# A change to a kernel

A Trainium2 kernel in raw Bass. Each change is traced through the code before it is run; then its result is given, and at the end why.

## The inputs

From the reference program:

~~~python
D_MODEL = 1024
BATCH = 1
SEQ = 256
DEPTH = 1
MIX_WIDTH = D_MODEL
CONV_WIDTH = MIX_WIDTH // 2
FFT_WIDTH = MIX_WIDTH - CONV_WIDTH
GROUP_DIM = 64
CONV_HEADS = CONV_WIDTH // GROUP_DIM
FFT_GROUPS = FFT_WIDTH // GROUP_DIM
IN_PROJ_WIDTH = 3 * CONV_WIDTH + FFT_WIDTH
CONV_K = 3
MEM_LEN = 256
XATTN_HEADS = 4
XATTN_HEAD_DIM = D_MODEL // XATTN_HEADS
N_EXPERTS = 32
TOP_K = 4
D_EXPERT = D_MODEL
SWIGLU_LIMIT = 7.0
SWIGLU_ALPHA = 1.702
ROW_BLOCK = 128
EPS = 1e-5
DEPTH_2 = 4
N_MIXERS = 3
ROPE_THETA = 500000.0
EPS_2 = 1e-6
Q_BLOCK = 128
MASK_VALUE = -1e30
A_HEADS = 8
A_HEAD_DIM = D_MODEL // A_HEADS // 2
A_V_DIM = 2 * A_HEAD_DIM
A_ROT = A_HEAD_DIM // 4
B_HEADS = 16
B_Q_RANK = 384
B_KV_RANK = 256
B_NOPE = 64
B_ROPE = 32
B_V = 64
C_GROUPS = ((128, 1), (512, 4), (2048, 16))
C_HEADS = 16
C_HEAD_DIM = 64
C_ROT = C_HEAD_DIM // 4
C_BLOCK = 64
FFN_DIM = -(-8 * D_MODEL // (3 * 256)) * 256
N_A = (DEPTH_2 + 2) // 3
N_B = (DEPTH_2 + 1) // 3
N_C = DEPTH_2 // 3
def setup_inputs(seed=0):
    out = dict(first_inputs(seed))
    for name, value in second_inputs(seed + 1).items():
        if name != "x":
            out[name + "_2"] = value
    return out
def setup_inputs(seed=0):
    import zlib
    import numpy as np
    out = dict(_drawn_inputs(seed))
    spreads = {}
    factors = {'norm_xattn': 8.0,
     'b_gate_up': 3.304,
     'b_down': 2.682,
     'final_norm_2': 2.829,
     'a_lambda_q2_2': 3.265,
     'a_subln_2': 3.262,
     'b_q_norm_2': 8.0,
     'b_kv_norm_2': 8.0}
    for name, (base, spread) in spreads.items():
        noise = np.random.default_rng([zlib.crc32(name.encode()), seed]).standard_normal(out[name].shape)
        drawn = base * np.exp(spread * noise) if base else spread * noise
        out[name] = jnp.asarray(drawn.astype(out[name].dtype))
    for name, factor in factors.items():
        out[name] = (out[name] * factor).astype(out[name].dtype)
    return out
~~~

## The kernel

This version passes the check below. Parts that the changes do not touch are left out, as marked.

~~~python
import math
import numpy as np
import concourse.bass as bass
from concourse import mybir
from contextlib import ExitStack
F32 = mybir.dt.float32
F32R = mybir.dt.float32r
I32 = mybir.dt.int32
ALU = mybir.AluOpType
ACT = mybir.ActivationFunctionType
AX = mybir.AxisListType
D = 1024
# ... lines 13 to 18 left out
GROUP = 64
E = 32
TOP = 4
CAP = 64
LEVELS = S // CAP
ITEMS = E + 16
FB = 22
EPS1, EPS2 = 1e-5, 1e-6
LIMIT, ALPHA = 7.0, 1.702
R = 4
SR = 2
UW = 2048
MSLOTS = 12
MASKED = -1e30
CONST = {}
def const_table():
    cols = []
    def put(name, a):
        a = np.asarray(a, np.float64).reshape(P, -1)
        CONST[name] = (sum(c.shape[1] for c in cols), a.shape[1])
        cols.append(a)
    put("ones", np.ones((P, P)))
    put("ident", np.eye(P))
    put("before", np.triu(np.ones((P, P)), 1))
    put("slot", np.tile(np.arange(CAP), (P, 2)))
# ... lines 44 to 51 stand in the diff
    near = np.abs(q - k) <= 64
    for name, ok in (("mask0", near), ("mask1", (q - k) % 4 == 0), ("mask2", (q - k) % 16 == 0)):
        m = np.where(ok, 0.0, MASKED * 8.0)
        put(name, m.reshape(NT, P, S).transpose(1, 0, 2) if name == "mask0" else m[0:P])
    return np.concatenate(cols, 1).astype(np.float32)
def dft_table():
    t = np.arange(S)
    ang = 2 * np.pi * ((t[:, None] * t[None, :]) % S) / S
    cs = np.concatenate([np.cos(ang), np.sin(ang)], 1) / math.sqrt(S)
    seq = cs.reshape(NT, P, 2 * S).transpose(1, 0, 2).reshape(P, -1)
    c = np.arange(GROUP)
    ang = 2 * np.pi * ((c[:, None] * c[None, :]) % GROUP) / GROUP
    two = np.eye(P // GROUP)
    own = [np.kron(two, f) / math.sqrt(GROUP) for f in (np.cos(ang), -np.sin(ang))]
    return np.concatenate([seq, *own], 1).astype(np.float32)
def rotation(head, at, r):
    m = np.zeros((head, head))
    for i in range(r):
# ... lines 70 to 82 stand in the diff
DFT = dft_table()
PARAM_SIZES = [
    ("norm_mix", 8), ("norm_mem", 8), ("norm_xattn", 8), ("norm_ffn", 8), ("norm_final", 8),
    ("g_conv", 4), ("g_fft", 4), ("conv_w", 12), ("attn", 32), ("ffn", 32), ("final2", 8),
    ("q_norm", 3), ("kv_norm", 2), ("subln", 2), ("b_router", 64), ("lam", 8 * 64),
]
PARAM = {}
_at = 0
for _n, _w in PARAM_SIZES:
    PARAM[_n] = _at
    _at += _w
NPARAM = _at
PRE = {"w_in": 0, "w_k": 8, "w_v": 12, "w_out": 16, "w_q": 20, "w_o": 24}
N_PRE = 28
POST = {}
_at = 0
LAYER_UNITS = {"a_qkv": 12, "a_o": 4, "b_a": 3, "b_q": 6, "b_k": 4, "b_v": 4, "b_o": 4, "c_qkv": 36, "c_o": 4}
LAYERS = [["a_qkv", "a_o"], ["b_a", "b_q", "b_k", "b_v", "b_o"], ["c_qkv", "c_o"], ["a_qkv", "a_o"]]
FFN_UNITS = FB + FB // 2
for _l, _names in enumerate(LAYERS):
    for _n in _names:
        POST[_n, _l] = _at
        _at += LAYER_UNITS[_n]
    POST["ffn", _l] = _at
    _at += FFN_UNITS
N_POST = _at
def program(nc, x, mem, consts, dft, params, pre, post, router, bgu, bdown, wgu, wdn, out):
    ctx = ExitStack()
    with ctx:
        def sb(name, shape, dt=F32):
            return ctx.enter_context(nc.sbuf_tensor(name, shape, dt))
        def sem(name):
            return ctx.enter_context(nc.semaphore(name))
# ... lines 116 to 141 left out
        bank = [ctx.enter_context(nc.psum_tensor(f"bank{b}", [P, 512], F32)) for b in range(8)]
        def c(name):
            a, n = CONST[name]
            return con[:, a:a + n]
        def g(name, k=0):
            return par[:, PARAM[name] + k:PARAM[name] + k + 1]
        def blocks(a, w=S):
            return a.rearrange("p (b n) -> p b n", n=w)
        def f32(a):
            return a.bitcast(F32)
        def area(at, n):
            return big[:, at * 256:(at + n) * 256]
        ones, ident = c("ones"), c("ident")
        s_x, s_mem, s_const = sem("x_loaded"), sem("mem_loaded"), sem("const_loaded")
        s_eps = sem("eps_set")
        pre_in = [sem(f"pre_in{i}") for i in range(R)]
        pre_done, pre_hi, pre_lo = sem("pre_unit_done"), sem("pre_unit_rounded"), sem("pre_unit_split")
        moe_in = [sem(f"moe_in{i}") for i in range(MSLOTS)]
        moe_used = sem("moe_unit_used")
        post_in = [sem(f"post_in{i}") for i in range(R)]
        post_done, post_hi, post_lo = sem("post_unit_done"), sem("post_unit_rounded"), sem("post_unit_split")
        s_nhi, s_nlo = sem("norm_rounded"), sem("norm_split")
        s_osp = sem("att_out_rounded")
        s_evac = sem("tile_evacuated")
        s_xadd = sem("residual_added")
        s_sq, s_sum, s_root, s_rstd, s_norm = (sem(n) for n in ("norm_squared", "norm_summed", "norm_root", "norm_rstd", "norm_ready"))
        s_hhi, s_hlo, s_hsq, s_hss, s_hsum, s_hroot, s_hrstd = (sem("hand_" + n) for n in ("rounded", "split", "squared", "reduced", "summed", "root", "rstd"))
        s_fg, s_full, s_fb = sem("ffn_gate_scaled"), sem("ffn_hidden"), sem("ffn_bank_done")
# ... lines 170 to 175 stand in the diff
        s_sig = sem("ffn_sigmoid")
        s_out = sem("out_written")
        block = ctx.enter_context(nc.Block())
        class Phase:
            def __init__(self, arrived, hi, lo, done, n):
                self.arrived, self.hi, self.lo, self.done, self.n = arrived, hi, lo, done, n
                self.width = {}
            def cols(self, u):
                return self.width.get(u, UW)
        PRE_PH = Phase(pre_in, pre_hi, pre_lo, pre_done, N_PRE)
        POST_PH = Phase(post_in, post_hi, post_lo, post_done, N_POST)
        for l_, names_ in enumerate(LAYERS):
            for n_ in names_:
                kc_ = {"b_q": 3, "b_k": 2, "b_v": 2}.get(n_, KB)
                for u_ in range(LAYER_UNITS[n_]):
                    POST_PH.width[POST[n_, l_] + u_] = kc_ * 256
        def split_act(act, ph, u, i=0, per=0):
            if u >= ph.n:
                return
            w = ph.cols(u)
            act.wait_ge(ph.arrived[u % R], 16 * (u // R + 1) + i * (16 * per // R))
# ... lines 197 to 218 left out
        def add_norm(name, src, dst, gain, n, eps, src_wait, dst_wait):
# ... lines 220 to 222 left out
            if isinstance(dst, tuple):
                dst, lo = dst
            split_base = sum(len(j["src"]) for j in NORMS if j["lo"] is not None)
            NORMS.append(dict(name=name, src=src, dst=dst, lo=lo, split_base=split_base, gain=gain, n=n, eps=eps, src_wait=src_wait, dst_wait=dst_wait, hands=hands))
            return len(NORMS) - 1
        def norm_ready(eng, j, k=None):
            n = len(NORMS[j]["src"]) if k is None else k + 1
            if NORMS[j]["lo"] is not None:
# ... lines 231 to 233 left out
        def norm_act(act, j):
# ... lines 235 to 239 left out
            if m["hands"]:
                act.wait_ge(s_hss, m["hands"])
# ... lines 242 to 248 left out
            if m["lo"] is not None:
# ... lines 250 to 262 left out
        def norm_dve(dve, j):
# ... lines 264 to 266 left out
            split = m["lo"] is not None
# ... lines 268 to 272 left out
            for k, a in enumerate(m["src"]):
                m["src_wait"](dve, k)
                dve.scalar_tensor_tensor(out[k], a, g(m["gain"][0], m["gain"][1] + k), rstd[:, :], ALU.mult, ALU.mult).then_inc(s_norm, 1)
# ... lines 276 to 279 left out
        class Link:
            n = 0
            def __call__(self, ins, dve):
                ins.then_inc(s_link, 1)
                self.n += 1
                dve.wait_ge(s_link, self.n)
# ... lines 286 to 297 left out
        def project_first(pe, ph, u, t, kind, src, hand):
# ... lines 299 to 302 left out
            for k in range(KB):
                xh, xl = src[k]
                pe.wait_ge(s_hhi, KB * hand.j + k + 1)
                for h in range(2):
                    cs = slice(h * P, (h + 1) * P)
                    oh = o[:, h * S:(h + 1) * S]
                    first = k == 0 and h == 0
                    if kind == "T":
                        pe.matmul(oh, wh[:, k, cs], xh, start=first, stop=False, skip_group_check=True)
                        pe.matmul(oh, wl[:, k, cs], xh, start=False, stop=False, skip_group_check=True)
                    else:
                        pe.matmul(oh, xh[:, cs], wh[:, k, :], start=first, stop=False, skip_group_check=True)
                        pe.matmul(oh, xh[:, cs], wl[:, k, :], start=False, stop=False, skip_group_check=True)
                pe.wait_ge(s_hlo, KB * hand.j + k + 1)
                for h in range(2):
                    cs = slice(h * P, (h + 1) * P)
                    oh = o[:, h * S:(h + 1) * S]
                    if kind == "T":
# ... lines 321 to 324 left out
        def project(pe, ph, u, t, kind, src, kc=KB, i=0, per=0, tper=None, between=None):
            wait_unit(pe, ph, u, i, per)
            tile_free(pe, t, i, per if tper is None else tper)
            wh, wl = (w_[:, u % SR, 0:kc * 256].rearrange("p (k n) -> p k n", k=kc) for w_ in (w_hi, w_lo))
            o = tile_bank(t)
            for h in range(2):
                if h and between is not None:
                    between(pe)
                if kind == "T":
# ... lines 334 to 337 left out
        class Hand:
            def __init__(self, gain, eps, ready, free=None, src=None):
# ... lines 340 to 343 left out
                self.splits = sum(len(m["src"]) for m in NORMS if m["lo"] is not None)
# ... lines 345 to 350 left out
            def square(self, act, i):
                if i == 0:
# ... lines 353 to 356 left out
                    if self.j:
                        act.wait_ge(s_hss, self.j)
                act.activation(sq[:, 2 * i:2 * i + 2, :], self.src[:, 2 * i:2 * i + 2, :], ACT.Square).then_inc(s_hsq, 1)
            def lo(self, dve, i):
                self.ready(dve, i)
                for k in (2 * i, 2 * i + 1):
                    dve.wait_ge(s_hhi, KB * self.j + k + 1)
                    dve.scalar_tensor_tensor(hl[:, k, :], self.src[:, k, :], g(self.gain[0], self.gain[1] + k), f32(ht[:, k, :]), ALU.mult, ALU.subtract).then_inc(s_hlo, 1)
            def reduce(self, dve):
# ... lines 366 to 368 left out
                dve.tensor_reduce(ssq[:, :], sq.rearrange("p k n -> p n k"), AX.X, ALU.add).then_inc(s_hss, 1)
            def total(self, pe):
                pe.wait_ge(s_hss, self.j + 1)
# ... lines 372 to 402 left out
                    h.lo(dve, i)
            stage(act=act_, dve=dve_)
        def tile_done(eng, ph, u, i=0, per=0):
            eng.wait_ge(ph.done, u + 1 + i * per)
        his = [ht[:, k, :] for k in range(KB)]
        los = [hl[:, k, :] for k in range(KB)]
        hts = list(zip(his, los))
        xts = [xt[:, k, :] for k in range(KB)]
        z = [area(k, 1) for k in range(12)]
        u_tok = area(12, 4).rearrange("p (t n) -> p t n", t=NT)
        pq = area(16, 8).rearrange("p (b n) -> p b n", n=2 * S)
        yf = [area(24 + k, 1) for k in range(CB)]
        yc = [area(28 + k, 1) for k in range(CB)]
        cv = big[:, 32 * 256:32 * 256 + CB * (S + 2)].rearrange("p (b n) -> p b n", n=S + 2)
        dft_s = area(64, 5)
        dft_seq = dft_s[:, 0:1024].rearrange("p (t n) -> p t n", t=NT)
        mt = [area(40 + k, 1) for k in range(KB)]
        kx = [area(48 + k, 1) for k in range(KB)]
        vx = area(56, 8).rearrange("p (t n) -> p t n", t=NT)
        qx = [area(64 + k, 1) for k in range(KB)]
        memt = blocks(area(40, 8))
# ... lines 424 to 429 stand in the diff
            return [(a[0][:, k, :], a[1][:, k, :]) for k in range(KB)]
        xadds = [0]
        STAGES = []
        def stage(pe=None, act=None, dve=None, sp=None):
            STAGES.append(dict(pe=pe, act=act, dve=dve, sp=sp))
        def loads(ph, dram, u0, n, width=UW):
            def run(sp):
                for u in range(u0, u0 + n):
                    if u >= R:
                        sp.wait_ge(ph.lo, u - R + 1)
                    sp.dma_start(ring[:, u % R, 0:width], dram[u, :, 0:width]).then_inc(ph.arrived[u % R], 16)
            return run
        def splits_act(ph, u0, n):
            def run(act):
                for u in range(u0, u0 + n):
                    split_act(act, ph, u + SR)
            return run
        def copy_stage(name, ph, dram, u0, kinds, src, src_ready, dests, kc=KB, hand=None):
            n = len(kinds)
            t0 = add_tiles(name, n)
            def pe_(pe):
                if hand is None:
                    src_ready(pe)
                for i in range(n):
                    if hand is not None and i == 0:
                        project_first(pe, ph, u0, t0, kinds[0], src, hand)
                    else:
                        project(pe, ph, u0 + i, t0 + i, kinds[i], src, kc, between=hand.total if hand is not None and i == 1 else None)
            def act_(act):
                for i in range(n):
                    split_act(act, ph, u0 + i + SR)
                    if hand is not None and i == 0:
                        hand.root(act)
            def dve_(dve):
                if hand is not None:
                    hand.reduce(dve)
                for i in range(n):
                    split_dve(dve, ph, u0 + i + SR)
                    if hand is not None and i == 0:
# ... lines 469 to 471 left out
                    if scale[0] is None:
                        dve.tensor_copy(dests[i], tb[:, :].rearrange("p (a n) -> p a n", a=2)).then_inc(s_evac, 1)
                    elif kinds[i] == "T":
                        dve.tensor_tensor(dests[i], tb[:, :].rearrange("p (a n) -> p a n", a=2), rows2, ALU.mult).then_inc(s_evac, 1)
                    else:
                        dve.tensor_scalar(dests[i][:, 0, :], tb[:, 0:S], column(0), None, ALU.mult)
                        dve.tensor_scalar(dests[i][:, 1, :], tb[:, S:2 * S], column(1), None, ALU.mult).then_inc(s_evac, 1)
            scale = [hand or (True if src_ready == "scaled" else None)]
            if src_ready == "scaled":
                src_ready = none
            stage(pe=pe_, dve=dve_, act=act_, sp=loads(ph, dram, u0, n, kc * 256))
            return t0 + n
        def resid_stage(name, ph, dram, u0, src, src_ready, gain=None, eps=None):
# ... lines 485 to 488 left out
            def pe_(pe):
                src_ready(pe)
                for i in range(4):
                    project(pe, ph, u0 + i, t0 + i, "T", src)
# ... lines 493 to 524 left out
        def none(*a):
# ... lines 526 to 528 left out
        def attention(name, heads, groups, twins, q, k, v, pv_parts, o_dst, scale, ready, masks=None, coef=None, o_free=None):
# ... lines 530 to 604 left out
            def maxes(dve, h):
# ... lines 606 to 622 left out
                dve.tensor_scalar(sm[:, m:m + 2 * twins], sm[:, m:m + 2 * twins], -scale, None, ALU.mult).then_inc(s_max, 1)
# ... lines 624 to 634 left out
            def norms(dve, h):
# ... lines 636 to 638 left out
                if twins == 2:
                    link(dve.tensor_scalar(sm[:, r + 2:r + 4], sm[:, r + 2:r + 4], coef, None, ALU.mult), dve)
                    for t in range(NT):
                        ins = dve.tensor_scalar(pr(h, 1)[:, t, :], pr(h, 1)[:, t, :], sm[:, r + 2 + t:r + 3 + t], None, ALU.mult)
                    link(ins, dve)
                    for t in range(NT):
                        ins = dve.scalar_tensor_tensor(pr(h)[:, t, :], pr(h)[:, t, :], sm[:, r + t:r + t + 1], pr(h, 1)[:, t, :], ALU.mult, ALU.add)
                else:
                    for t in range(NT):
                        ins = dve.tensor_scalar(pr(h)[:, t, :], pr(h)[:, t, :], sm[:, r + t:r + t + 1], None, ALU.mult)
# ... lines 649 to 656 left out
            def outs(dve, n):
                if o_free is not None and n == 0:
# ... lines 659 to 665 left out
                if isinstance(o_dst(n), tuple):
# ... lines 667 to 672 left out
                    dve.tensor_copy(o_dst(n), src).then_inc(s_o, 1)
            def dve_(dve):
                maxes(dve, 0)
                for h in range(heads):
                    if h + 1 < heads:
                        maxes(dve, h + 1)
                    norms(dve, h)
                    if h >= 1:
                        if not pairs:
                            outs(dve, h - 1)
                        elif h % 2 == 0:
                            outs(dve, h // 2 - 1)
                outs(dve, heads // 2 - 1 if pairs else heads - 1)
            def act_(act):
                exps(act, 0)
                for h in range(heads):
                    if h + 1 < heads:
                        exps(act, h + 1)
                    turned(act, h)
            stage(pe=pe_, act=act_, dve=dve_)
# ... lines 693 to 698 stand in the diff
            r0 = rope_count[0]
# ... lines 700 to 705 stand in the diff
                return sum(1 for x_ in spec[:l] if x_[1])
            turned_at = [l for l in range(n) if spec[l][1]]
            def wait_two_before(eng, l, i):
                a = index(l)
                if a >= 2:
                    eng.wait_ge(s_evac, t0 + turned_at[a - 2] + 1 + i * n)
                elif r0 or times > 1 or t0:
                    eng.wait_ge(s_evac, t0 + i * n)
            def place(l, i):
                kind, turned_, at, _ = spec[l]
                if kind == "T":
                    a = big[:, at * 256:at * 256 + 512] if isinstance(i, int) else big[:, bass.ds(i * (step * 256) + at * 256, 512)]
                    return a.rearrange("p (a n) -> p a n", a=2)
                m, o = at
                if isinstance(i, int):
                    a = big[:, m * 256:m * 256 + 2048]
                else:
# ... lines 723 to 728 stand in the diff
                pe.matmul(bank[1 + r % 2][:, :], R_, raw[:, r % 2, :], start=True, stop=True).then_inc(s_rot, 1)
            def body_pe(pe, i):
                for l in range(n):
                    if hand is not None and isinstance(i, int) and l == 0:
                        project_first(pe, ph, u0, t0, spec[0][0], src, hand)
                        continue
                    project(pe, ph, u0 + l, t0 + l, spec[l][0], src, kc, i, n, between=hand.total if hand is not None and isinstance(i, int) and l == 1 else None)
                    if l >= 1 and spec[l - 1][1]:
                        rot_one(pe, l - 1, i)
                if spec[n - 1][1]:
                    rot_one(pe, n - 1, i)
            def body_act(act, i):
                for l in range(n):
                    split_act(act, ph, u0 + l + SR, i, n)
                    if hand is not None and isinstance(i, int) and l == 1:
                        hand.root(act)
                    if l not in turned_at:
                        continue
                    r = r0 + index(l)
# ... lines 748 to 758 stand in the diff
                    if not (first and l == 1):
                        split_dve(dve, ph, u0 + l + SR, i, n)
                    if first and l == 0:
# ... lines 762 to 769 stand in the diff
                            dve.tensor_copy(place(l, i), b2).then_inc(s_evac, 1)
                        else:
                            dve.tensor_scalar(place(l, i)[:, 0, :], tb[:, 0:S], column(0), None, ALU.mult)
                            dve.tensor_scalar(place(l, i)[:, 1, :], tb[:, S:2 * S], column(1), None, ALU.mult).then_inc(s_evac, 1)
                        continue
                    r = r0 + index(l)
# ... lines 776 to 783 stand in the diff
            def pe_(pe):
                if hand is None:
                    src_ready(pe)
                body_pe(pe, 0)
                if times > 1:
                    with pe.Fori(1, times) as i:
                        body_pe(pe, i)
            def act_(act):
                body_act(act, 0)
                if times > 1:
                    with act.Fori(1, times) as i:
                        body_act(act, i)
            def dve_(dve):
                base = link.n
                body_dve(dve, 0, base, 0)
                if times > 1:
                    with dve.Fori(1, times) as i:
                        body_dve(dve, i, base, i * per_r)
                link.n = base + per_r * times
            def sp_(sp):
                if times == 1:
                    return loads(ph, dram, u0, n, kc * 256)(sp)
                with sp.Fori(0, times) as i:
# ... lines 807 to 811 left out
            return t0 + n * times
# ... lines 813 to 818 left out
        def ffn_stage(l, hand, gain, eps):
            u0 = POST["ffn", l]
# ... lines 821 to 834 left out
            def out_unit(pe, j, i=0):
                u = ou(j)
                last = j == FB // 2 - 1
                wait_unit(pe, POST_PH, u, i, UP)
# ... lines 839 to 851 left out
            def step_pe(pe, j, i=0):
                for u, q, o in in_order(j):
                    if o is not None:
                        out_unit(pe, o, i)
                    elif q == 0:
                        project_first(pe, POST_PH, u, t0, "T", hts, hand)
                    else:
                        project(pe, POST_PH, u, t0 + q, "T", hts, KB, i, UP, TP, between=hand.total if q == 1 else None)
            def each(eng, step):
                for j in (0, 1):
                    step(eng, j, 0)
                with eng.Fori(0, LOOPS) as i:
                    for j in range(2, 2 + JL):
                        step(eng, j, i)
                step(eng, FB // 2 - 1, 0)
# ... lines 867 to 879 left out
            def step_act(act, j, i):
                if j == 0:
                    split_act(act, POST_PH, gu(0) + SR)
                    hand.root(act)
                    split_act(act, POST_PH, gu(1) + SR)
# ... lines 885 to 889 left out
                for u, q, o in in_order(j):
                    if o is None:
                        sigmoid(act, q, i)
                    split_act(act, POST_PH, u + SR, i, UP)
                    if o is None:
                        round_hidden(act, q, i)
            def act_(act):
# ... lines 897 to 900 left out
                split_act(act, POST_PH, ou(FB // 2 - 1) + SR)
# ... lines 902 to 904 left out
            def scale_gate(dve, q, i):
# ... lines 906 to 909 left out
                dve.tensor_tensor(gsc[:, q % 2, :], tb[:, 0:S], rows, ALU.mult).then_inc(s_fg, 1)
                dve.wait_ge(s_fg, g0 + q + 1 + i * TP)
                dve.tensor_tensor(gup[:, q % 2, :], gsc[:, q % 2, :], tb[:, S:2 * S], ALU.mult)
            def hidden(dve, q, i, base):
                k = base + q + i * TP
                dve.wait_ge(s_sig, g0 + q + 1 + i * TP)
                dve.tensor_tensor(sr2[:, q % 2, :], sgm[:, q % 2, :], rows, ALU.mult).then_inc(s_link, 1)
                dve.wait_ge(s_link, k + 1)
                if g0 + q >= 2:
                    dve.wait_ge(s_hid, g0 + q - 1 + i * TP)
                dve.tensor_tensor(full[:, q % 2, :], gup[:, q % 2, :], sr2[:, q % 2, :], ALU.mult).then_inc(s_full, 1)
# ... lines 921 to 925 left out
            def step_dve(dve, j, i, base):
                if j == 0:
                    hand.reduce(dve)
                    split_dve(dve, POST_PH, gu(0) + SR)
# ... lines 930 to 933 left out
                    split_dve(dve, POST_PH, gu(1) + SR)
# ... lines 935 to 938 left out
                for u, q, o in in_order(j):
                    if o is None:
# ... lines 941 to 945 left out
                    split_dve(dve, POST_PH, u + SR, i, UP)
            def dve_(dve):
# ... lines 948 to 950 left out
                if not out_hand:
                    split_dve(dve, POST_PH, ou(FB // 2 - 1) + SR)
# ... lines 953 to 961 left out
                if out_hand:
                    out_hand.lo(dve, 3)
                    split_dve(dve, POST_PH, ou(FB // 2 - 1) + SR)
            def sp_(sp):
                loads(POST_PH, post, u0, 5)(sp)
                with sp.Fori(0, LOOPS) as i:
                    for n_ in range(UP):
                        u = u0 + 5 + n_
                        sp.wait_ge(post_lo, u - R + 1 + i * UP)
                        sp.dma_start(ring[:, u % R, :], post[bass.ds(i * UP + u, 1), :, :].rearrange("a p n -> (a p) n")).then_inc(post_in[u % R], 16)
                loads(POST_PH, post, u0 + 29, 4)(sp)
# ... lines 973 to 992 left out
        s_lam, s_lame, s_lamn = sem("lambda_sums"), sem("lambda_exps"), sem("lambda_ready")
        INIT = [0.8 - 0.6 * math.exp(-0.3 * i) for i in (0, 3)]
        def lam_dve(dve):
            a = PARAM["lam"]
            for n in range(4):
                lo = a + n * 128
                link(dve.tensor_tensor(lamw[:, :], par[:, lo:lo + 64], par[:, lo + 64:lo + 128], ALU.mult), dve)
# ... lines 1000 to 1003 left out
            for l in range(2):
                link(dve.tensor_tensor(lam_neg[:, l:l + 1], lam_e[:, 5 + 2 * l:6 + 2 * l], lam_e[:, 4 + 2 * l:5 + 2 * l], ALU.subtract), dve)
                dve.tensor_scalar(lam_neg[:, l:l + 1], lam_neg[:, l:l + 1], -INIT[l], None, ALU.add).then_inc(s_lamn, 1)
                dve.tensor_scalar(sub_g[:, l:l + 1], g("subln", l), 1.0 - INIT[l], None, ALU.mult).then_inc(s_lamn, 1)
# ... lines 1008 to 1024 left out
        dests = [blocks(area(2 * i, 2)) for i in range(6)] + [u_tok[:, :, 0:256], u_tok[:, :, 256:512]]
        t_in = copy_stage("w_in", PRE_PH, pre, PRE["w_in"], "TTTTTTNN", hts, none, dests, hand=h_mix)
        s_conv = sem("conv_ready")
# ... lines 1028 to 1045 left out
        def conv_dve(dve):
# ... lines 1047 to 1049 left out
            link(dve.tensor_tensor(cv[:, :, 1:S + 1], blocks(area(4, 4)), blocks(area(8, 4)), ALU.mult), dve)
            for b in range(CB):
                dve.tensor_scalar(yc[b], cv[:, b, 0:S], g("conv_w", b), None, ALU.mult)
            for w in (1, 2):
                link(dve.memset(small[:, 60:61], 0.0), dve)
                for b in range(CB):
                    dve.scalar_tensor_tensor(yc[b], cv[:, b, w:w + S], g("conv_w", 4 * w + b), yc[b], ALU.mult, ALU.add)
            link(dve.memset(small[:, 60:61], 0.0), dve)
            dve.tensor_tensor(blocks(area(28, 4)), blocks(area(28, 4)), blocks(area(0, 4)), ALU.mult).then_inc(s_conv, 1)
# ... lines 1059 to 1061 left out
        copy_stage("w_k", PRE_PH, pre, PRE["w_k"], "TTTT", hts, none, [blocks(area(48 + 2 * i, 2)) for i in range(4)], hand=h_mem)
        copy_stage("w_v", PRE_PH, pre, PRE["w_v"], "NNNN", hts, "scaled", [vx[:, :, i * 256:(i + 1) * 256] for i in range(4)])
        ys_ = rounded("mix", 0, 8)
        n_conv = norm_stage("conv", yc, ([a for a, _ in ys_[0:4]], [b for _, b in ys_[0:4]]), ("g_conv", 0), HALF, eps1, lambda eng, k: eng.wait_ge(s_conv, 1), lambda dve: dve.wait_ge(s_fpq, CB))
        n_fft = norm_stage("fft", yf, ([a for a, _ in ys_[4:8]], [b for _, b in ys_[4:8]]), ("g_fft", 0), HALF, eps1, lambda eng, k: eng.wait_ge(s_fpe, CB + k + 1), none)
        h_xa = resid_stage("w_out", PRE_PH, pre, PRE["w_out"], ys_, lambda pe: norm_ready(pe, n_fft), ("norm_xattn", 0), eps1)
        t_q = copy_stage("w_q", PRE_PH, pre, PRE["w_q"], "TTTT", hts, none, [blocks(area(64 + 2 * i, 2)) for i in range(4)], hand=h_xa)
# ... lines 1069 to 1073 left out
        t = resid_stage("w_o", PRE_PH, pre, PRE["w_o"], hts, lambda pe, o_n=o_n: pe.wait_ge(s_o, o_n))
        n_ffn = norm_stage("moe", xts, [area(56 + k, 1) for k in range(KB)], ("norm_ffn", 0), D, eps1, after_tiles(t), none)
# ... lines 1076 to 1087 left out
        pos_l, gate_l = (big[:, at:at + 256].rearrange("p (t l n) -> p t l n", t=NT, l=LEVELS) for at in (POS, GATE))
# ... lines 1089 to 1104 left out
        slots += [nc.alloc_sbuf_tensor_at(f"moe_w{k}", [P, UW], F32, offset=ht_at + UNIT * at)[:, :] for k, at in enumerate((3, 5, 4, 6, 0, 1, 2))]
        slots += [area(8, 8)]
        fours = [sem(n) for n in ("moe_const", "turned_tokens", "tokens_copied", "logits", "logit_max", "logit_exp", "gate_step", "positions", "item_list", "items_ready")]
        s_mc, s_ht, s_h2, s_lg, s_lm, s_le, s_gt, s_ps, s_il, s_items = fours
        (m_sel, m_gath, m_xg, m_bias, m_gue, m_th, m_g, m_u, m_sig, m_gs, m_h, m_ys, m_tsel, m_selt, m_scat, m_add, m_tab) = (
            sem("moe_" + n) for n in ("selected", "gathered", "rows_copied", "own_bias", "gate_up_copied", "gate_up_turned", "gate_cut", "up_cut",
                                      "sigmoid", "gate_times_sigmoid", "hidden", "result_copied", "selection_turned", "selection_copied",
                                      "scattered", "added", "table_loaded"))
        s_gtp, s_gtc, s_bd, s_bda = sem("gates_turned"), sem("gates_copied"), sem("down_bias_done"), sem("down_bias_added")
        s_big = sem("residual_after_moe")
# ... lines 1115 to 1282 left out
        def moe_dve(dve):
# ... lines 1284 to 1297 left out
            for t_ in range(NT):
                dve.tensor_scalar(st_[:, 4 + t_:5 + t_], top8[:, t_, 0:1], -1.0, None, ALU.mult).then_inc(s_lm, 1) if t_ else \
                    dve.tensor_scalar(st_[:, 4 + t_:5 + t_], top8[:, t_, 0:1], -1.0, None, ALU.mult)
# ... lines 1301 to 1309 left out
            ins = dve.tensor_scalar(st_[:, 0:2], st_[:, 0:2], -1.0, float(TOP), ALU.mult, ALU.add)
# ... lines 1311 to 1315 left out
            for t_ in range(NT):
                ins = dve.scalar_tensor_tensor(tmp[:, t_, :], eqs[cur][:, t_, 16:48], st_[:, t_:t_ + 1], equal[:, t_, :], ALU.is_le, ALU.mult)
# ... lines 1318 to 1323 left out
            link(dve.tensor_tensor(gates, gates, chosen, ALU.mult), dve)
            link(dve.tensor_reduce(st_[:, 8:10], gates, AX.X, ALU.add), dve)
            link(dve.reciprocal(st_[:, 10:12], st_[:, 8:10]), dve)
            for t_ in range(NT):
                ins = dve.tensor_scalar(gates[:, t_, :], gates[:, t_, :], st_[:, 10 + t_:11 + t_], None, ALU.mult)
# ... lines 1329 to 1332 left out
            link(dve.tensor_tensor(tmp, tmp, chosen, ALU.mult), dve)
# ... lines 1334 to 1340 left out
            dve.tensor_scalar(over[0:NC, 8:24], c("slot")[0:NC, 0:16], over[0:NC, 4:5], over[0:NC, 0:1], ALU.is_equal, ALU.mult).then_inc(s_il, 1)
# ... lines 1342 to 1353 left out
            def select(i, first=False):
                code = 0 if first else dve.value_load(items[0:1, bass.ds(i + 1, 1)], min_val=0, max_val=LEVELS * E - 1)
                for t_ in range(NT):
                    pc = big[:, POS + t_ * P:POS + t_ * P + 1] if first else big[:, bass.ds(POS + t_ * P + code, 1)]
                    gc = big[:, GATE + t_ * P:GATE + t_ * P + 1] if first else big[:, bass.ds(GATE + t_ * P + code, 1)]
                    dve.tensor_scalar(sel[:, t_, :], c("slot")[:, 0:CAP], pc, None, ALU.is_equal)
                    ins = dve.tensor_scalar(selw[:, t_, :], c("slot"), pc, gc, ALU.is_equal, ALU.mult)
# ... lines 1361 to 1366 left out
            def activate(f, i):
# ... lines 1368 to 1376 left out
                dve.tensor_tensor(gs[:, f % 2, :], g_s[:, f % 2, :], sg[:, f % 2, :], ALU.mult).then_inc(m_gs, 1)
# ... lines 1378 to 1380 left out
                dve.scalar_tensor_tensor(hid[:, 2 * f:2 * f + 2, :].rearrange("p k n -> p (k n)"), u_s[:, f % 2, :], 1.0 - LIMIT, gs[:, f % 2, :], ALU.max, ALU.mult).then_inc(m_h, 1)
# ... lines 1382 to 1390 left out
                activate(2, i)
                activate(3, i)
                for b_ in range(4):
                    dve.wait_ge(m_scat, 4 * i + b_ + 5)
                    p_ = (0, 2, 1, 3)[b_]
                    o = xt[:, 2 * p_:2 * p_ + 2, :]
                    dve.tensor_tensor(o, o, bank[(0, 1, 4, 5)[b_]][:, :].rearrange("p (a n) -> p a n", a=2), ALU.add).then_inc(m_add, 1)
            dve.wait_ge(m_add, 4 * n + 4)
            dve.memset(over[:, 60:61], 0.0).then_inc(s_big, 1)
        stage(pe=moe_pe, act=moe_act, dve=moe_dve, sp=moe_sp)
        moe_stage = lambda eng, k: eng.wait_ge(s_big, 1)
        first_splits(POST_PH)
        n_fin = norm_stage("first_final", xts, xts, ("norm_final", 0), D, eps1, moe_stage, none)
        oa_, ob_, oc_ = rounded("a_out", 40, 48), rounded("b_out", 44, 52), ys_
        sl = dict(sq=sem("subln_squared"), sm=sem("subln_summed"), rt=sem("subln_root"), rd=sem("subln_ready"), nm=sem("subln_scaled"), hi=sem("subln_rounded"))
        sl_n = [0]
        for l in range(4):
            if l == 0:
                h_a = Hand(("attn", 0), eps2, lambda eng, i: norm_ready(eng, n_fin, 2 * i + 1))
                hand_stage(h_a)
            h_ffn = (("ffn", 8 * l), eps2)
# ... lines 1412 to 1418 stand in the diff
                                lambda h, j, t_: [area(h, 1)[64 * j:64 * j + 64, t_ * P:(t_ + 1) * P]],
                                lambda h, j: [area(8 + h, 1)[64 * j:64 * j + 64, :]],
                                lambda h, ch, part: va[:, ch, h * P:(h + 1) * P], "one",
                                lambda n: oa[n], 64 ** -0.5, lambda pe, t=t: pe.wait_ge(s_evac, t), coef=lam_neg[:, lam:lam + 1])
                def sub_act(act, k=sl_n[0], o_n=o_n):
                    for h in range(8):
                        act.wait_ge(s_o, o_n - 8 + h + 1)
                        act.activation(sq[:, h, :], oa[h], ACT.Square).then_inc(sl["sq"], 1)
                    for b in range(4):
                        act.wait_ge(sl["sm"], 4 * k + b + 1)
                        act.activation(area(32 + 2 * b, 2), bank[b][:, :], ACT.Sqrt, bias=eps2[:, 0:1], scale=1.0 / P).then_inc(sl["rt"], 1)
                    for h in range(8):
                        act.wait_ge(sl["nm"], 8 * k + h + 1)
                        act.activation(oa_[h][0], oa[h], ACT.Copy).then_inc(sl["hi"], 1)
                def sub_pe(pe, k=sl_n[0], o_n=o_n):
                    pe.wait_ge(s_o, o_n)
                    for h in range(8):
                        pe.wait_ge(sl["sq"], 8 * k + h + 1)
                        mm = pe.matmul(bank[h // 2][:, (h % 2) * S:(h % 2 + 1) * S], ones, sq[:, h, :], start=True, stop=True)
                        if h % 2:
                            mm.then_inc(sl["sm"], 1)
                def sub_dve(dve, k=sl_n[0], lam=lam):
                    for b in range(4):
                        dve.wait_ge(sl["rt"], 4 * k + b + 1)
                        link(dve.reciprocal(area(32 + 2 * b, 2), area(32 + 2 * b, 2)), dve)
                        for h in (2 * b, 2 * b + 1):
                            dve.scalar_tensor_tensor(oa[h], oa[h], sub_g[:, lam:lam + 1], area(32 + h, 1), ALU.mult, ALU.mult).then_inc(sl["nm"], 1)
# ... lines 1446 to 1450 left out
                h_f = resid_stage(f"a_o{l}", POST_PH, post, POST["a_o", l], oa_, lambda pe, n=sl_n[0]: pe.wait_ge(sl["rd"], 8 * n), *h_ffn)
            elif l == 1:
                t = copy_stage("b_a", POST_PH, post, POST["b_a", l], "TTT", hts, none, [blocks(area(2 * i, 2)) for i in range(3)], hand=h_a)
                lat = lambda eng, k, t=t: eng.wait_ge(s_evac, t)
                s_kr, s_krd = sem("k_rope_rotated"), sem("k_rope_ready")
# ... lines 1456 to 1458 left out
                def kr_dve(dve):
                    dve.wait_ge(s_kr, 1)
                    dve.tensor_tensor(area(14, 1), area(5, 1), c("cs_b")[:, 0:S], ALU.mult)
                    link(dve.tensor_tensor(area(15, 1), bank[1][:, 0:S], c("cs_b")[:, S:2 * S], ALU.mult), dve)
                    dve.tensor_tensor(area(6, 1), area(14, 1), area(15, 1), ALU.add).then_inc(s_krd, 1)
                    dve.wait_ge(s_krd, 1)
                stage(pe=kr_pe, dve=kr_dve)
                n_q = norm_stage("b_q", [area(k, 1) for k in range(3)], (his[0:3], los[0:3]), ("q_norm", 0), 384, eps2, lat, none)
                n_kv = norm_stage("b_kv", [area(3 + k, 1) for k in range(2)], (his[3:5], los[3:5]), ("kv_norm", 0), 256, eps2, lat, none)
                spec = [("T", i >= 4, 16 + 2 * i, 0) for i in range(6)]
                rope_stage("b_qb", POST_PH, post, POST["b_q", l], spec, hts[0:3], lambda pe, n=n_q: norm_ready(pe, n), c("rot_b"), c("cs_b"), kc=3)
                kvs = hts[3:5]
                copy_stage("b_k", POST_PH, post, POST["b_k", l], "TTTT", kvs, lambda pe, n=n_kv: norm_ready(pe, n), [blocks(area(28 + 2 * i, 2)) for i in range(4)], kc=2)
                vb = area(36, 8).rearrange("p (t n) -> p t n", t=NT)
                t = copy_stage("b_v", POST_PH, post, POST["b_v", l], "NNNN", kvs, none, [vb[:, :, i * 256:(i + 1) * 256] for i in range(4)], kc=2)
                quad = [0, 2, 1, 3]
                o_n = attention("b", 16, 1, 1,
                                lambda h, j, t_: [area(16 + h // 2, 1)[64 * (h % 2):64 * (h % 2) + 64, t_ * P:(t_ + 1) * P],
                                                  area(24 + h // 4, 1)[32 * quad[h % 4]:32 * quad[h % 4] + 32, t_ * P:(t_ + 1) * P]],
                                lambda h, j: [area(28 + h // 2, 1)[64 * (h % 2):64 * (h % 2) + 64, :], area(6, 1)[32 * quad[h % 4]:32 * quad[h % 4] + 32, :]],
                                lambda h, ch, part: vb[:, ch, h * 64:h * 64 + 64], "half",
                                lambda n: ob_[n], 96 ** -0.5, lambda pe, t=t: pe.wait_ge(s_evac, t))
# ... lines 1481 to 1487 stand in the diff
                                lambda h, j, t_: [area(8 * j + h // 2, 1)[64 * (h % 2):64 * (h % 2) + 64, t_ * P:(t_ + 1) * P]],
                                lambda h, j: [area(24 + 8 * j + h // 2, 1)[64 * (h % 2):64 * (h % 2) + 64, :]],
                                lambda h, ch, part: vc[ch // 2][:, ch % 2, h * 64:h * 64 + 64], "half",
                                lambda n: oc_[n], 64 ** -0.5, lambda pe, t=t: pe.wait_ge(s_evac, t), masks=masks)
                h_f = resid_stage("c_o", POST_PH, post, POST["c_o", l], oc_, lambda pe, o_n=o_n: pe.wait_ge(s_o, o_n), *h_ffn)
            h_a = ffn_stage(l, h_f, ("attn", 8 * l + 8) if l < 3 else None, eps2)
        src_wait = after_tiles(h_a)
        n_last = norm_stage("last", xts, [area(k, 1) for k in range(KB)], ("final2", 0), D, eps2, src_wait, none)
        def last_sp(sp):
            norm_ready(sp, n_last)
            sp.dma_start(out, blocks(area(0, 8))).then_inc(s_out, 16)
            sp.wait_ge(s_out, 16)
        stage(sp=last_sp)
        @block.sync
        def _(sp):
            for st in STAGES:
                if st["sp"]:
                    st["sp"](sp)
        @block.tensor
        def _(pe):
# ... lines 1508 to 1523 left out
def lay_out(inputs):
# ... lines 1525 to 1527 left out
    def col(v):
        return v.reshape(-1, P).T
# ... lines 1530 to 1544 left out
    post = []
    for l in range(4):
        if l in (0, 3):
            post += units(a["a_w_qkv_2"][l // 3]) + units(a["a_w_o_2"][l // 3])
        elif l == 1:
            w = a["b_w_a_2"][0]
            post += units(np.concatenate([w[:, :640], w[:, 640:], w[:, 640:], w[:, 640:], w[:, 640:]], 1))
            q = a["b_w_qb_2"][0].reshape(384, 16, 96)
            order = [4 * b + o for b in range(4) for o in (0, 2, 1, 3)]
            post += units(np.concatenate([q[:, :, :64].reshape(384, 1024), q[:, order, 64:].reshape(384, 512)], 1))
            kv = a["b_w_kvb_2"][0].reshape(256, 16, 128)
            post += units(kv[:, :, :64].reshape(256, 1024)) + units(kv[:, :, 64:].reshape(256, 1024))
            post += units(a["b_w_o_2"][0])
        else:
            post += units(a["c_w_qkv_2"][0]) + units(a["c_w_o_2"][0])
        gu, dn = gate_up(a["f_w_gu_2"][l], FB * P), rows(a["f_w_out_2"][l])
        post += [gu[0], gu[1]]
        for j in range(1, FB // 2):
            post += [gu[2 * j], gu[2 * j + 1], dn[j - 1]]
        post.append(dn[FB // 2 - 1])
# ... lines 1565 to 1570 left out
    return {
        "xin": channels(a["x"][0]), "memin": channels(a["mem"][0]), "consts": CONSTS, "dft": DFT, "params": params,
        "pre": np.stack(pre), "post": np.stack(post),
# ... lines 1574 to 1579 left out
def kernel(**inputs):
# ... lines 1581 to 1586 left out
    program(nc, aps["xin"], aps["memin"], aps["consts"], aps["dft"], aps["params"], aps["pre"], aps["post"],
# ... lines 1588 to 1591 left out
~~~

## The check

Each version is built for the chip and then run in the instruction-level simulator with its race detector on. The run must end, and the outputs must be finite and agree with the reference within bounds. A version can fail by a data race, a semaphore race, a deadlock, NaN or inf, wrong values, a read of memory that it has not written, or a refusal by the build. The simulator fills memory that was never written with NaN and refuses most reads of bytes that still belong to an earlier tile.

## Change 1, to the kernel above

~~~diff
--- before.py
+++ after.py
@@ -44,8 +44,7 @@
     put("code", (E + np.arange(P))[:, None])
     put("expert", (np.arange(P) % E)[:, None])
     put("limit", (CAP * (1 + np.arange(P) // E))[:, None])
-    put("rot_ac", rotation(64, 0, 8))
-    put("cs_ac", rope_table(64, 0, 8))
+    put("cs_ac", rope_table(64, 0, 8, -1.0))
     put("rot_b", rotation(32, 0, 16))
     put("cs_b", rope_table(32, 0, 16))
     q, k = np.arange(S)[:, None], np.arange(S)[None, :]
@@ -70,13 +69,13 @@
         m[at + r + i, at + i] = -1.0
         m[at + i, at + r + i] = 1.0
     return np.kron(np.eye(P // head), m)
-def rope_table(head, at, r):
+def rope_table(head, at, r, first=1.0):
     pos = np.arange(S, dtype=np.float32)
     inv = (np.float32(500000.0) ** (-np.arange(0, 2 * r, 2, dtype=np.float32) / np.float32(2 * r))).astype(np.float32)
     ang = (pos[:, None] * inv[None, :]).astype(np.float32).astype(np.float64)
     c, s = np.ones((head, S)), np.zeros((head, S))
     c[at:at + r], c[at + r:at + 2 * r] = np.cos(ang).T, np.cos(ang).T
-    s[at:at + r], s[at + r:at + 2 * r] = np.sin(ang).T, np.sin(ang).T
+    s[at:at + r], s[at + r:at + 2 * r] = first * np.sin(ang).T, np.sin(ang).T
     c, s = np.tile(c, (P // head, 1)), np.tile(s, (P // head, 1))
     return np.concatenate([c, s], 1)
 CONSTS = const_table()
@@ -170,6 +169,7 @@
         s_hid = sem("ffn_hidden_rounded")
         s_tab = sem("rope_table_scaled")
         s_link = sem("dve_step")
+        s_swap, s_blank = [sem(f"rope_swapped{a}") for a in range(2)], sem("rope_rows_blank")
         s_raw, s_rot = sem("rope_raw"), sem("rope_rotated")
         s_fpq, s_fpe, s_fy = sem("fft_seq_done"), sem("fft_seq_copied"), sem("fft_group_done")
         s_sc, s_max, s_exp, s_prob, s_tr, s_pt, s_pv, s_o = (sem("att_" + n) for n in ("scores", "max", "exp", "prob", "turned", "probt", "pv", "out"))
@@ -424,6 +424,7 @@
         raw = probt[:, 0:1024].rearrange("p (a n) -> p a n", a=2)
         flat = prob[:, :, :].rearrange("p a n -> p (a n)")
         scaled = flat[:, 0:512]
+        swapped = flat[:, 512:1536].rearrange("p (a n) -> p a n", a=2)
         m1, m2 = (blocks(flat[:, at:at + 512]) for at in (2048, 2560))
         def rounded(name, hi, lo):
             a = [nc.alloc_sbuf_tensor_at(name + n, [P, KB, S], F32R, offset=big_at + at * S * 4) for n, at in (("_hi", hi), ("_lo", lo))]
@@ -693,6 +694,7 @@
             return base["o"] + (heads // 2 if pairs else heads)
         rope_count = [0]
         table_count = [0]
+        swap_count = [0]
         def rope_stage(name, ph, dram, u0, spec, src, src_ready, rot, tabs, kc=KB, times=1, step=0, hand=None):
             n = len(spec)
             t0 = add_tiles(name, n * times)
@@ -700,6 +702,12 @@
             per_r = sum(1 for x_ in spec if x_[1])
             rope_count[0] += per_r * times
             R_ = rot
+            w0 = swap_count[0]
+            tables0 = table_count[0]
+            if hand is not None:
+                table_count[0] += 1
+            if rot is None:
+                swap_count[0] += per_r * times
             tabs_ = tabs if hand is None else scaled
             cos2, sin2 = (tabs_[:, a * S:(a + 1) * S].unsqueeze(1).to_broadcast([P, 2, S]) for a in range(2))
             def index(l):
@@ -723,6 +731,8 @@
                     a = big[:, bass.ds(i * (step * 256) + m * 256, 2048)]
                 return a.rearrange("p (t n) -> p t n", t=NT)[:, :, o * 256:(o + 1) * 256]
             def rot_one(pe, l, i):
+                if R_ is None:
+                    return
                 r = r0 + index(l)
                 pe.wait_ge(s_raw, r + 1 + i * per_r)
                 wait_two_before(pe, l, i)
@@ -748,11 +758,20 @@
                     tile_done(act, ph, u0 + l, i, n)
                     wait_two_before(act, l, i)
                     act.activation(raw[:, r % 2, :], tile_bank(t0 + l)[:, :], ACT.Copy).then_inc(s_raw, 1)
+                    if R_ is None:
+                        if hand is not None and isinstance(i, int) and l == 0:
+                            act.wait_ge(s_blank, tables0 + 1)
+                        act.wait_ge(s_raw, r + 1 + i * per_r)
+                        for at in (0, 64):
+                            act.dma_start(swapped[at:at + 8, r % 2, :], raw[at + 8:at + 16, r % 2, :]).then_inc(s_swap[r % 2], 16)
+                            act.dma_start(swapped[at + 8:at + 16, r % 2, :], raw[at:at + 8, r % 2, :]).then_inc(s_swap[r % 2], 16)
             def body_dve(dve, i, base, dyn):
                 k = 0
                 first = hand is not None and isinstance(i, int)
                 if first:
                     hand.reduce(dve)
+                    dve.wait_ge(s_hss, hand.j + 1)
+                    dve.memset(swapped, 0.0).then_inc(s_blank, 1)
                 for l in range(n):
                     tb = tile_bank(t0 + l)
                     b2 = tb[:, :].rearrange("p (a n) -> p a n", a=2)
@@ -762,8 +781,7 @@
                         split_dve(dve, ph, u0 + 1 + SR, i, n)
                         hand.rstd(dve, t0)
                         dve.tensor_tensor(blocks(scaled), blocks(tabs), rows2, ALU.mult).then_inc(s_tab, 1)
-                        dve.wait_ge(s_tab, 1 + table_count[0])
-                        table_count[0] += 1
+                        dve.wait_ge(s_tab, tables0 + 1)
                     if not spec[l][1]:
                         tile_done(dve, ph, u0 + l, i, n)
                         if hand is None:
@@ -776,8 +794,12 @@
                     dve.wait_ge(s_raw, r + 1 + i * per_r)
                     dve.wait_ge(s_evac, t0 + l + i * n)
                     dve.tensor_tensor(m1, blocks(raw[:, r % 2, :]), cos2, ALU.mult)
-                    dve.wait_ge(s_rot, r + 1 + i * per_r)
-                    dve.tensor_tensor(m2, blocks(bank[1 + r % 2][:, :]), sin2, ALU.mult).then_inc(s_link, 1)
+                    if R_ is None:
+                        dve.wait_ge(s_swap[r % 2], 64 * ((w0 + index(l)) // 2 + 1) + i * (32 * per_r))
+                    else:
+                        dve.wait_ge(s_rot, r - w0 + 1)
+                    turned_rows = swapped[:, r % 2, :] if R_ is None else bank[1 + r % 2][:, :]
+                    dve.tensor_tensor(m2, blocks(turned_rows), sin2, ALU.mult).then_inc(s_link, 1)
                     k += 1
                     dve.wait_ge(s_link, base + k + dyn)
                     dve.tensor_tensor(place(l, i), m1, m2, ALU.add).then_inc(s_evac, 1)
@@ -1412,7 +1434,7 @@
             if l in (0, 3):
                 lam = 0 if l == 0 else 1
                 spec = [("T", True, 2 * i) for i in range(8)] + [("N", False, (16, i)) for i in range(4)]
-                t = rope_stage(f"a_qkv{l}", POST_PH, post, POST["a_qkv", l], [(*x_, 0) for x_ in spec], hts, none, c("rot_ac"), c("cs_ac"), hand=h_a)
+                t = rope_stage(f"a_qkv{l}", POST_PH, post, POST["a_qkv", l], [(*x_, 0) for x_ in spec], hts, none, None, c("cs_ac"), hand=h_a)
                 va = area(16, 8).rearrange("p (t n) -> p t n", t=NT)
                 oa = [area(24 + h, 1) for h in range(8)]
                 o_n = attention(f"a{l}", 8, 1, 2,
@@ -1481,7 +1503,7 @@
                 h_f = resid_stage("b_o", POST_PH, post, POST["b_o", l], ob_, lambda pe, o_n=o_n: pe.wait_ge(s_o, o_n), *h_ffn)
             else:
                 spec = [("T", True, 2 * i, 0) for i in range(4)] + [("T", True, 24 + 2 * i, 0) for i in range(4)] + [("N", False, (48, i), 0) for i in range(4)]
-                t = rope_stage("c_qkv", POST_PH, post, POST["c_qkv", l], spec, hts, none, c("rot_ac"), c("cs_ac"), times=3, step=8, hand=h_a)
+                t = rope_stage("c_qkv", POST_PH, post, POST["c_qkv", l], spec, hts, none, None, c("cs_ac"), times=3, step=8, hand=h_a)
                 vc = [area(48 + 8 * j, 8).rearrange("p (t n) -> p t n", t=NT) for j in range(3)]
                 masks = [c(f"mask{j}") for j in range(3)]
                 o_n = attention("c", 16, 3, 1,
~~~

### Trace

1. Hunks in order.
- Constants: `rot_ac` goes; `cs_ac` is built with `first=-1.0`.
- `rope_table`: the sine of rows `at:at+r` is multiplied by `first`.
- Semaphores: `s_swap[0..1]` and `s_blank` are new.
- `swapped`: columns 512..1535 of `flat` (buffer `prob`), two slots of 512.
- `swap_count`, `w0` and `tables0`: counts taken while stages are described.
- `rot_one`: PE returns when `R_` is None.
- `body_act`: waits, then four ACT-queue DMAs from `raw` to `swapped` per rotated unit.
- `body_dve`: a memset of `swapped`, a fixed `s_tab` threshold, a new source for `m2`, a new `s_rot` threshold.
- The calls for `a_qkv0`, `a_qkv3` and `c_qkv` pass None for `rot`; `b_qb` keeps `c("rot_b")`.

2. Arithmetic. The old matrix has `m[at + r + i, at + i] = -1.0` and `m[at + i, at + r + i] = 1.0`. Since matmul computes lhsT.T @ rhs, row i became -raw[8+i] and row 8+i became raw[i], for i in 0..7, in each 64-row head. The DMAs give `swapped[at:at+8]` = raw[at+8:at+16] and `swapped[at+8:at+16]` = raw[at:at+8], for at 0 and 64. The minus is now in the sine of rows 0..7. The products match. Every other row has sine 0 and needs only finite contents. `cs_b` uses the default `first=1.0`, so layer 1 keeps its sign.

3. Are the rows that no DMA writes ever read unset? DVE reads all 128 partitions of `swapped[:, r % 2, :]`. `dve.memset(swapped, 0.0).then_inc(s_blank, 1)` covers both slots in each stage with a hand, and all three None stages have one. ACT waits `s_blank` before its first DMA at l=0; l=1 follows on the same queue. DVE waits for the swap counts those DMAs raise, so the memset precedes the reads. Trips 1 and 2 of `c_qkv` leave the zeros alone, because the DMAs write only rows 0..15 and 64..79.

4. `s_blank` and `s_tab` values. `tables0` is 0 for `a_qkv0`; `b_qb` has no hand and leaves the count at 1; `c_qkv` gets 1 and `a_qkv3` gets 2. The waits are 1, 2, 3. Each stage raises each semaphore once, since `first` needs an int `i` and the Fori trips have none. The values match.

5. `s_swap` values. Each unit issues four DMAs of 16, so 64. `a_qkv0`: r = 0..7, w0 = 0; unit 0 waits 64 on slot 0, unit 1 waits 64 on slot 1, unit 7 waits 64*(7//2+1) = 256 on slot 1. `b_qb` adds two to `rope_count` and none to `swap_count`. `c_qkv`: r0 = 10, w0 = 8, same parity. Its first unit waits 64*(8//2+1) = 320, which is 256+64. Trip 1 adds 32*8 = 256, four units per slot; trip 2 index 7 waits 64*8+512 = 1024. After it each slot holds 256+768 = 1024. `a_qkv3`: r0 = 34, w0 = 32, first wait 64*17 = 1088. All agree, and per_r = 8 keeps the slot fixed across trips.

6. Can some of a later unit's increments meet an earlier wait? The Trainium skill's DMA page warns that DMAs in flight sharing a semaphore can fill each other's count. Here the four of one unit share it and the wait asks for the full total. The next four on that slot are two rotated units later. ACT first passes `wait_two_before`: `t0 + turned_at[a - 2] + 1 + i * n`, the evacuation of unit a-2, whose add follows DVE's `s_swap` wait. For a = 0 or 1 the threshold is `t0 + i * n`, all tiles before the trip; t0 is nonzero for every one of these stages because `w_in` and later stages add tiles earlier. In `c_qkv` trip 1, that is t0+12, after trip 0's last V tile. Closed by those waits.

7. Reuse of the data slots. `raw[r % 2]` is rewritten by ACT only after that same evacuation, so the DMAs that read it have landed. `swapped[r % 2]` is rewritten only after the `m2` instruction that read it has raised `s_link` and the add has raised `s_evac`. Before a DMA is issued, `act.wait_ge(s_raw, r + 1 + i * per_r)` holds the queue until the copy completes; issue order is not relied on. `s_raw` counts both kinds of stages, as r does.

8. Does `swapped` meet another tenant of `flat`? `scaled` is 0..511, `m1` 2048..2559, `m2` 2560..3071; 512..1535 is disjoint. `sq` could share memory with `prob` in lines left out, but the memset waits `s_hss` at `hand.j + 1`, so the reduction has finished reading. That reduction needs squares of the finished residual, so earlier attention and FFN work is also behind it. Afterwards attention's PE waits `s_evac` at t, and the first writes of `prob` there follow the scores, so new `prob` contents come after the last `m2`. Whether anything else lives at 512..1535 during this stage is in lines left out.

9. Deadlock? ACT at l=0 now waits for the memset. DVE reaches it after `hand.reduce`, which needs squares; those are not called in this stage's `body_act`, so they belong to the earlier one. DVE then performs the l=0 splits and waits in `hand.rstd` for a root that ACT computes at l=1. ACT passes l=0 with only the tile, the memset and its own copy, and issues the DMAs without waiting on them. At l=1 it splits and runs `hand.root`. No cycle appears. PE at u0 needs the earlier hand splits and the units; `hand.total` at l=1 needs the same `s_hss`.

10. `b_qb`. The threshold `r - w0 + 1` is 8-8+1 = 1, then 2. `s_rot` is now raised only by `b_qb`, twice. No `i` term is needed, as times is 1. Banks 1 and 2 lose PE writes in the other stages; tile reuse goes by `s_evac`, still raised by the add. No wait elsewhere in the printed lines asks for the old `s_rot` total.

11. Legality. ACT-issued DMAs are HWDGE, which cannot cast. `prob` is turned against `ident` and `probt` multiplies F32 values from `big`, and `raw` multiplies F32 `rot_b`; this points to F32 on both, though the declarations are left out. The DMA operands have 8 partitions and contiguous 512-element rows, partition in dim 0. `m2` has two SBUF inputs, both starting at partition 0, the same quadrant. Three semaphores are added to a printed list below the 256 on the core, of which some are reserved. `const_table` shrinks, and `c("rot_ac")` has no printed caller left.

12. Weighing. No fault was found. The riskiest new access is the ACT-queue write of `swapped` while DVE reads the other slot and will revisit this one; it closes through `wait_two_before` and `dve.wait_ge(s_swap[r % 2], 64 * ((w0 + index(l)) // 2 + 1) + i * (32 * per_r))`. The remaining doubt is the unseen buffer declarations. The forecast is that the version passes.

Verdict before the run: it passes the check (chance of passing: 83 in 100).

### Result

The version passed the check. It also gave the right result on a Trainium2 chip.

## Why change 1 passed

A near version failed with a semaphore race:

~~~text
SemaphoreRace: DVE (I-15340) waits for semaphore $154 rope_swapped >= 64, which can be met by Activation (I-12516) (incremented it to 16), Activation (I-12517) (incremented it to 32), Activation (I-12518) (incremented it to 48), Activation (I-12519) (incremented it to 64) and also by Activation (I-12530) (incremented it to 80), Activation (I-12531) (incremented it to 96), Activation (I-12532) (incremented it to 112), Activation (I-12533) (incremented it to 128): on hardware the wait may pass after either.
~~~

From that version to this one:

~~~diff
--- before.py
+++ after.py
@@ -170,5 +170,5 @@
         s_tab = sem("rope_table_scaled")
         s_link = sem("dve_step")
-        s_swap, s_blank = sem("rope_swapped"), sem("rope_rows_blank")
+        s_swap, s_blank = [sem(f"rope_swapped{a}") for a in range(2)], sem("rope_rows_blank")
         s_raw, s_rot = sem("rope_raw"), sem("rope_rotated")
         s_fpq, s_fpe, s_fy = sem("fft_seq_done"), sem("fft_seq_copied"), sem("fft_group_done")
@@ -764,6 +764,6 @@
                         act.wait_ge(s_raw, r + 1 + i * per_r)
                         for at in (0, 64):
-                            act.dma_start(swapped[at:at + 8, r % 2, :], raw[at + 8:at + 16, r % 2, :]).then_inc(s_swap, 16)
-                            act.dma_start(swapped[at + 8:at + 16, r % 2, :], raw[at:at + 8, r % 2, :]).then_inc(s_swap, 16)
+                            act.dma_start(swapped[at:at + 8, r % 2, :], raw[at + 8:at + 16, r % 2, :]).then_inc(s_swap[r % 2], 16)
+                            act.dma_start(swapped[at + 8:at + 16, r % 2, :], raw[at:at + 8, r % 2, :]).then_inc(s_swap[r % 2], 16)
             def body_dve(dve, i, base, dyn):
                 k = 0
@@ -796,7 +796,7 @@
                     dve.tensor_tensor(m1, blocks(raw[:, r % 2, :]), cos2, ALU.mult)
                     if R_ is None:
-                        dve.wait_ge(s_swap, 64 * (w0 + index(l) + 1) + i * (64 * per_r))
+                        dve.wait_ge(s_swap[r % 2], 64 * ((w0 + index(l)) // 2 + 1) + i * (32 * per_r))
                     else:
-                        dve.wait_ge(s_rot, r + 1 + i * per_r)
+                        dve.wait_ge(s_rot, r - w0 + 1)
                     turned_rows = swapped[:, r % 2, :] if R_ is None else bank[1 + r % 2][:, :]
                     dve.tensor_tensor(m2, blocks(turned_rows), sin2, ALU.mult).then_inc(s_link, 1)
~~~

The place most easily broken is the count that DVE waits for before it reads `swapped`. Each rotated unit issues four DMAs of 16 from the ACT queue, and the DMAs of the next unit, on the other slot, may be in flight at the same time: `wait_two_before` holds ACT only for the unit two back.

The near version put both slots on one `s_swap`. Its message shows DVE waiting for `rope_swapped >= 64`, met by I-12516 to I-12519 and also by I-12530 to I-12533, which raise the count to 80 through 128. Those are the first unit's four DMAs and the next unit's four: in the near version only the first rotated unit waits for 64, and ACT issues the units in order. The Trainium skill's DMA page states the rule: two DMAs in flight on one semaphore can fill each other's count, so each in-flight slot needs its own.

Here `s_swap[r % 2]` gives each slot its own semaphore, and the wait becomes `64 * ((w0 + index(l)) // 2 + 1) + i * (32 * per_r)`. The next four DMAs on that slot come only after `s_evac` of the unit two back, whose add follows the `s_swap` wait. So the 64 can come from that unit's DMAs alone.

The `s_rot` hunk matters to the count too: only `b_qb` still raises it, so with r at 8 and 9 the thresholds must be 1 and 2. With `r + 1` they would be 9 and 10, beyond the two increments; the near version's message stops before that.

The trace in hindsight. The forecast was right. Step 6 decided it: it asked whether a later unit's increments could meet an earlier wait, and closed the question with the per-slot semaphore and `wait_two_before`. Step 5's values recount correctly: 320 for the first `c_qkv` unit, 1024 per slot at its end, 1088 for the first `a_qkv3` unit. Step 10's `s_rot` thresholds of 1 and 2 also hold. Step 9's list of what ACT needs at l=0 is short: `split_act` and `wait_two_before` also wait there, and the pass shows no deadlock from either. The float type of `prob` and `probt` in step 11 was inferred, and step 8's question of other tenants at columns 512..1535 rested on left-out lines; the pass shows no fault from either. In step 9 the place of the square calls was also inferred.

To carry over. When a PE rotation is replaced by DMAs into two alternating slots, check that slots whose DMAs may be in flight together have their own semaphores, and that the next DMAs on a slot are issued only after the wait on its previous count has passed or after the increments that this wait counts.
